# A change to a kernel

A Trainium2 kernel in raw Bass. Each change is traced through the code before it is run; then its result is given, and at the end why.

## The inputs

From the reference program:

~~~python
D_MODEL = 1024
BATCH = 1
SEQ = 512
DEPTH = 1
EPS = 1e-6
A_GROUPS = 8
A_GROUP_DIM = D_MODEL // A_GROUPS
A_WIDTH = A_GROUPS * A_GROUP_DIM
CHUNK = 128
B_HEADS = 8
B_HEAD_DIM = D_MODEL // 16
B_V_DIM = 2 * B_HEAD_DIM
QK_WIDTH = B_HEADS * 2 * B_HEAD_DIM
B_WIDTH = B_HEADS * B_V_DIM
Q_BLOCK = 128
IN_COLS = 2 * A_WIDTH + 2 * QK_WIDTH + B_WIDTH
N_GROUPS = 4
EXPERTS_PER_GROUP = 8
N_EXPERTS = N_GROUPS * EXPERTS_PER_GROUP
TOP_K = 2
D_EXPERT = D_MODEL // 4
MOE_BLOCK = 128
CHUNK_2 = 64
SB_BLOCK = 128
DN_HEADS = 4
DN_DK = 128
DN_DV = 128
DN_CONV = 4
SB_HEADS = 8
SB_DH = 64
DN_WIDTH = DN_HEADS * DN_DV
SB_WIDTH = SB_HEADS * SB_DH
N_BRANCH = 2
A_QKV1 = 2 * DN_HEADS * DN_DK + DN_WIDTH
A_Z1 = A_QKV1 + DN_WIDTH
A_B1 = A_Z1 + DN_HEADS
A_A1 = A_B1 + DN_HEADS
B_QKV1 = A_A1 + 3 * SB_WIDTH
B_Z1 = B_QKV1 + SB_WIDTH
G1 = B_Z1 + N_BRANCH * D_MODEL
PROJ_WIDTH = G1
_drawn_inputs = setup_inputs
def setup_inputs(seed=0):
    out = dict(first_inputs(seed))
    for name, value in second_inputs(seed + 1).items():
        if name != "x":
            out[name + "_2"] = value
    return out
def setup_inputs(seed=0):
    import zlib
    import numpy as np
    out = dict(_drawn_inputs(seed))
    spreads = {}
    factors = {'v_norm_g': 3.841,
     'b_s': 3.051,
     'q_norm_g': 4.395,
     'k_norm_g': 2.943,
     'lambda_k1': 5.281,
     'lambda_q2': 5.657,
     'sub_norm_g': 4.047,
     'b_gate': 3.865,
     'b_rg': 6.009,
     'b_re': 4.889,
     'norm_gain_2': 5.877,
     'b_gate_2': 8.0,
     'dn_out_gain_2': 8.0,
     'sb_q_gain_2': 8.0,
     'sb_k_gain_2': 8.0}
    for name, (base, spread) in spreads.items():
        noise = np.random.default_rng([zlib.crc32(name.encode()), seed]).standard_normal(out[name].shape)
        drawn = base * np.exp(spread * noise) if base else spread * noise
        out[name] = __import__('jax').numpy.asarray(drawn.astype(out[name].dtype))
    for name, factor in factors.items():
        out[name] = (out[name] * factor).astype(out[name].dtype)
    return out
~~~

## The kernel

This version passes the check below. Parts that the changes do not touch are left out, as marked.

~~~python
import collections
from contextlib import ExitStack
import concourse.bass as bass
import concourse.mybir as mybir
F32 = mybir.dt.float32
F32R = mybir.dt.float32r
I32 = mybir.dt.int32
U32 = mybir.dt.uint32
BF16 = mybir.dt.bfloat16
ALU = mybir.AluOpType
ACT = mybir.ActivationFunctionType
AX_X = mybir.AxisListType.X
MUL, ADD, SUB, MAX, MIN = ALU.mult, ALU.add, ALU.subtract, ALU.max, ALU.min
P = 128
BANKS = 8
BANK = 512
EPS = 1e-6
NEG = -1.0e30
class Signal:
    def __init__(self, sem, step=1):
        self.sem, self.step, self.count, self.at, self.counting = sem, step, 0, {}, True
    def mark(self, *event):
        self.count += self.step
        if event:
            assert self.counting or self.at[event] >= self.count, event
            if self.counting:
                self.at[event] = self.count
        return self.sem, self.step
    def also(self, *event):
        if self.counting:
            self.at[event] = self.count
# ... lines 32 to 39 left out
    def wait_ge(self, sem, value):
        if value > self.past.get(sem.name, 0):
            self.past[sem.name] = value
            self.e.wait_ge(sem, value)
# ... lines 44 to 52 left out
        return self
    def __exit__(self, *a):
        return False
class Banks:
    def __init__(self):
        self.of = {}
        self.begin()
    def begin(self):
        self.full, self.inside, self.before = collections.deque(range(BANKS)), [None] * BANKS, {}
    def take(self, key):
        b = self.full.popleft()
        self.before[key], self.inside[b], self.of[key] = self.inside[b], key, b
    def filled(self, key):
        self.full.append(self.of[key])
def build(nc, x, norm1_g, w_in, v_norm_g, w_s, b_s, q_norm_g, k_norm_g, lambda_q1, lambda_k1,
          lambda_q2, lambda_k2, sub_norm_g, w_up_a, w_up_b, w_gate, b_gate, w_out, norm2_g, w_rg,
          b_rg, w_re, b_re, w1, w3, w2, norm_gain_2, w_in_2, b_gate_2, conv_w_2, a_log_2,
          dt_bias_2, dn_out_gain_2, sb_q_gain_2, sb_k_gain_2, w_up_a_2, w_up_b_2, w_out_2, out):
    ctx = ExitStack()
    sem = lambda name: ctx.enter_context(nc.semaphore(name))
    sb = lambda name, shape, dt=F32: ctx.enter_context(nc.sbuf_tensor(name, shape, dt))
    SEQ, D = x.shape[1], x.shape[2]
    NT = SEQ // P
    KD = D // P
    HB = 4
    UNIT = 2048
# ... lines 79 to 82 left out
    NG, NE = w_rg.shape[2], w_re.shape[2]
# ... lines 84 to 88 left out
    PAIRS = NE // 2
    COLS = PAIRS + EXTRA
    assert NE % (2 * NG) == 0 and 2 * CAP == P and COLS <= P
    DH, DK = a_log_2.shape[1], 128
# ... lines 93 to 104 left out
    with nc.sbuf_tensor("w_plain", [P, 2 * NS, UNIT], F32) as w_plain:
# ... lines 106 to 108 left out
    with nc.sbuf_tensor("h_plain", [P, 4, UNIT], F32) as h_plain:
        pass
    hthi = sb("hthi", [P, KD, SEQ], F32R)
    htlo = sb("htlo", [P, KD, SEQ], F32R)
    with nc.sbuf_tensor("y_plain", [P, 2, KD, SEQ], F32) as y_plain:
# ... lines 114 to 117 left out
    W = sb("work", [P, 4, UNIT])
    T = sb("scratch", [P, 5632])
# ... lines 120 to 125 left out
    mask = sb("mask", [P, 2, P], BF16)
    idx = sb("slot_tokens", [P, COLS], U32)
    PS = ctx.enter_context(nc.psum_tensor("PS", [P, BANKS, BANK], F32))
# ... lines 129 to 154 left out
    ident, ones, upper, vcols = const(P), const(P), const(P), const(P)
    level = [const(P) for _ in range(LEVELS)]
    same, causal = const(P), const(P)
    v_at, columns = [0], {}
# ... lines 159 to 161 left out
        columns[name] = vcols[:, at:at + n]
# ... lines 163 to 201 left out
    gq8 = {"q1": small(1), "q2": small(1)}
# ... lines 203 to 223 left out
    units, unit = [], {}
    def matrix(name, src, rows_, c0):
        unit[name] = len(units), rows_ // BANK
# ... lines 227 to 316 left out
    pe, ve, ac, po = (Signal(sem(f"{n}_done")) for n in ("tensor", "vector", "scalar", "pool"))
# ... lines 318 to 331 left out
    bank = Banks()
    def inside(*key):
        return PS[:, bank.of[key] if not pe.counting else 0, :]
    def emptied(key):
        done = ("out", *(key or ()))
        return ve[done] if done in ve.at else ac[done] if done in ac.at else (pe.sem, 0)
# ... lines 338 to 386 left out
    bat = T[0:NB, 3584:3584 + SEQ]
    ZA = m_all[:, 0:UNIT].rearrange("p (c n) -> p c n", c=HB)
    ZB = m_all[:, UNIT:2 * UNIT].rearrange("p (c n) -> p c n", c=HB)
    places = [T[:, n * BANK:(n + 1) * BANK] for n in range(11)]
    places += [W[:, 3, n * BANK:(n + 1) * BANK] for n in range(4)]
    places += [y_plain[:, a, n, :] for a in range(2) for n in range(KD)]
# ... lines 393 to 395 left out
    kd_of = [sets[0][4], places[25], places[26], sets[1][4]]
    qT_of = [sets[0][2], sets[1][2], places[27], places[28]]
    beside_sq = places[24].rearrange("p h n -> p (h n)")
    beside_nat = {"qb": raw[:, 1, :], "kb": raw[:, 2, :]}
    PAUSE = 5
    spread = lambda a, i: bc(by_tile(a, i), [P, DH, DK])
# ... lines 402 to 411 stand in the diff
    offs = {3: 0, 2: P, 1: 3 * P, 0: 6 * P}
    rounds = [((3, 2), 0, 3 * P), ((1,), 3 * P, 3 * P), ((0,), 6 * P, 4 * P)]
    sticks = [(pair, *r) for pair in range(SBH // 2) for r in rounds]
    STICKS, RING, STEEP = len(sticks), 3, 17.0
    SP_ = T[:, 0:4 * 10 * P].rearrange("p (b u n) -> p b u n", b=2, u=2)
    shares = [W[:, 3, 8 * P:14 * P], m_all[:, 0:6 * P], m_all[:, 6 * P:12 * P], W[:, 3, 0:8 * P]]
# ... lines 418 to 426 stand in the diff
        def fresh(*key):
            bank.take(key)
            on.wait_ge(*emptied(bank.before[key]))
            return PS[:, bank.of[key], :]
        def turn(o, i):
            n = i.shape[0]
            return e.transpose(o, i, ident[0:n, 0:n])
        def passes(o, lh, ll, rh, rl, start, stop):
            e.matmul(o, lh, rh, start=start, stop=False)
            e.matmul(o, lh, rl, start=False, stop=False)
            return e.matmul(o, ll, rh, start=False, stop=stop)
        def normalise_by_tile(tag):
            on.wait_ge(*po["ident"])
            for k in range(KD):
                bank.take((tag, k))
            for i in range(NT):
                on.wait_ge(*(ve[tag, "xs", i] if i < NT - 1 else ac[tag, "xs", i]))
                for k in range(KD):
                    if i == 0:
                        on.wait_ge(*emptied(bank.before[tag, k]))
# ... lines 447 to 458 left out
        def router(i):
            of = slice(i * (NG + NE), (i + 1) * (NG + NE))
# ... lines 461 to 468 left out
        def halves(j):
            return (a.rearrange("p (k n) -> p k n", k=HB) for a in split_place(j))
        def part(name, b, kh, turned, hi, lo, ready=None, by_k=None):
            j0, n = unit[name, b]
            j, last = j0 + kh, kh == n - 1
            wh, wl = halves(j)
            for c in range(HB):
                cols, key = slice(c * P, c * P + P), (name, b, c)
# ... lines 477 to 479 left out
                for k in range(HB):
                    kk = kh * HB + k
                    on.wait_ge(*ve["lo", j])
                    if ready:
                        on.wait_ge(*ready)
                    if kh == 0 and k == 0:
                        on.wait_ge(*emptied(bank.before[key]))
                    if by_k:
                        on.wait_ge(*by_k(kk))
# ... lines 489 to 494 left out
                    if k == HB - 1 and last:
                        m.then_inc(*pe.mark(*key))
# ... lines 497 to 499 left out
                    elif k == HB - 1 and c == HB - 1:
                        m.then_inc(*pe.mark("unit", j))
                    yield
        def product(name, b, turned, hi, lo, ready=None, by_k=None, first=0):
# ... lines 504 to 506 left out
        def natural_in_steps(name, b, ready):
            j0, n = unit[name, b]
            parts = [tuple(halves(j0 + kh)) for kh in range(n)]
            kt = n * HB
            for c0 in range(0, HB, 2):
                for c in (c0, c0 + 1):
                    bank.take((name, b, c))
                for kh in range(n):
                    for c in (c0, c0 + 1):
                        cols, key = slice(c * P, c * P + P), (name, b, c)
                        wh, wl = parts[kh]
                        for k in range(HB):
                            kk = kh * HB + k
                            on.wait_ge(*ve["lo", j0 + kh])
                            on.wait_ge(*ready)
                            if kk == 0:
                                on.wait_ge(*emptied(bank.before[key]))
                            m = passes(PS[:, bank.of[key], :], hthi[:, kk, cols], htlo[:, kk, cols], wh[:, k, :],
                                       wl[:, k, :], kk == 0, kk == kt - 1)
                            if kk == kt - 1:
# ... lines 527 to 534 stand in the diff
        ps = fresh("vectors")
        e.transpose(ps[:, 0:P], vrows[:, :], ident).then_inc(*pe.mark("vectors"))
        bank.filled(("vectors",))
        normalise_by_tile("n1")
        h_ready = ve["out", "n1", KD - 1]
        for b in range(2):
            product("va", b, False, hthi, htlo, by_k=lambda k: ve["out", "n1", k])
            if b == 0:
                on.wait_ge(*po["spatial"])
                for half in range(2):
                    ps = fresh("wst", half)
                    for g in range(4):
                        m = turn(ps[:, g * P:g * P + P], wsn[:, half * 4 + g, :])
                    m.then_inc(*pe.mark("wst", half))
                    bank.filled(("wst", half))
                    ps = fresh("bsb", half)
                    on.wait_ge(*po["ones"])
# ... lines 552 to 556 left out
            for g in range(4):
                gg = b * 4 + g
                ps = fresh("z", gg)
                on.wait_ge(*ve["va", b, "normed"])
# ... lines 561 to 566 left out
        def turn_block(tag, b, src, ready):
            on.wait_ge(*ready)
            s = tiles(src)
            for c in range(HB):
                ps = fresh("turned", tag, b, c)
                for i in range(NT):
                    m = turn(ps[:, i * P:i * P + P], s[:, i, c * P:c * P + P])
                m.then_inc(*pe.mark("turned", tag, b, c))
                bank.filled(("turned", tag, b, c))
        def scores(b, n):
            h, i = steps[n]
            w = P * (i + 1)
            for c in range(2):
                ps = fresh("scores", b, n, c)
                on.wait_ge(*ac["out", "turned", "q", b, HB - 1])
                on.wait_ge(*ac["out", "turned", "k", b, HB - 1])
# ... lines 583 to 625 left out
        for half in range(2):
            product("q", half, False, hthi, htlo, h_ready, first=half)
            if half == 0:
# ... lines 629 to 631 left out
                e.matmul(ps[:, 0:1], ones[0:1, :], lam3[0:1, :], start=True, stop=True).then_inc(*pe.mark("nlam"))
# ... lines 633 to 660 left out
        ps = fresh("biases")
# ... lines 662 to 680 left out
        ps = fresh("rank")
# ... lines 682 to 684 left out
        e.matmul(rp, upper, both5, start=True, stop=False, skip_group_check=True)
# ... lines 686 to 690 left out
        ps = fresh("info")
# ... lines 692 to 696 left out
        ps = fresh("info weights")
# ... lines 698 to 733 left out
        def down(m):
            u, j = m % 2, unit["down", m][0]
            w = [raw_place(j + x).rearrange("p (k n) -> p k n", k=2) for x in range(2)]
            for half in range(2):
                ps = fresh("down", m, half)
                cols = slice(half * BANK, half * BANK + BANK)
# ... lines 740 to 766 left out
        with e.If(v):
# ... lines 768 to 771 left out
            for j in range(EXTRA):
# ... lines 773 to 786 left out
                for half in range(2):
                    cols = slice(half * BANK, half * BANK + BANK)
# ... lines 789 to 793 left out
        h_ready = ve["out", "n3", KD - 1]
# ... lines 795 to 809 left out
        ps = fresh("ba")
# ... lines 811 to 815 left out
        ps = fresh("dta")
# ... lines 817 to 821 left out
        ps = fresh("bat")
# ... lines 823 to 830 left out
        ps = fresh("sums")
# ... lines 832 to 861 left out
        def decays(i):
            on.wait_ge(*ve["GR", i])
            ps = fresh("decay", i)
            e.matmul(ps, ones, sets[i % 2][11].rearrange("p h n -> p (h n)"), start=True, stop=True).then_inc(
                *pe.mark("decay", i))
            bank.filled(("decay", i))
        def turn_weighted(i):
            on.wait_ge(*ve["kb", i])
            turn4(i, "kbT", heads(NAT[:, i, NH:2 * NH]))
        def delta_tile(i):
# ... lines 872 to 903 left out
            for c in range(2):
# ... lines 905 to 924 left out
                m.then_inc(*pe.mark(("qS", c), i))
# ... lines 926 to 946 left out
        for n, _ in enumerate(part("zb", 0, 1, True, hthi, htlo, h_ready)):
# ... lines 948 to 950 left out
        chains, beside = [chain(0), chain(1)], beside_steps()
        while chains:
            for c in list(chains):
                if next(c, "end") == "end":
                    chains.remove(c)
# ... lines 956 to 1008 stand in the diff
            on.wait_ge(*ac["out", "turned", "kb", 0, HB - 1])
            for j in blocks:
                o = offs[j] - at
                for u in range(2):
                    R = slice(64 * u, 64 * u + 64)
                    m = e.matmul(z[:, u, o:o + widths[j]], kS[R, pair, j * P:j * P + P], qS[R, pair, j * P:SEQ],
                                 start=len(blocks) == 1, stop=False, skip_group_check=True)
            on.wait_ge(*ve["tri"])
            for j in blocks:
                o = offs[j] - at
                for u in range(2):
                    m = e.matmul(z[:, u, o:o + P], mask[:, 0, :], mask[:, 1, :], start=False, stop=True, skip_group_check=True)
            m.then_inc(*pe.mark("stick", s))
        def stick_rest(s):
            pair, blocks, at, w = sticks[s]
# ... lines 1024 to 1033 left out
        def stick_values(pair):
            b = out_bank(pair)
            on.wait_ge(*(emptied(before[b]) if pair < 2 else ve["out", "stick out", pair - 2]))
            on.wait_ge(*ac["out", "vb", 0, HB - 1])
            for s in (3 * pair + 2, 3 * pair + 1, 3 * pair):
                _, blocks, at, w = sticks[s]
                on.wait_ge(*ac["out", "stick", s])
                for j in reversed(blocks):
                    o = offs[j] - at
                    for u in range(2):
                        h, rows_ = 2 * pair + u, slice(SBD * u, SBD * u + SBD)
                        m = e.matmul(PS[rows_, b, j * P:SEQ], vS[:, j, h * SBD:(h + 1) * SBD],
# ... lines 1046 to 1053 stand in the diff
                stick_scores(s + 2)
            if s and s % 3 == 0:
# ... lines 1056 to 1064 stand in the diff
        for b in range(2):
            product("g2a", b, True, hthi, htlo, h_ready)
        for b in range(2):
            product("u2a", b, True, yhi[:, 0:4, :], ylo[:, 0:4, :], by_k=lambda k: ve["ya2", k])
        for b in range(2):
            product("g2b", b, True, hthi, htlo, h_ready)
        for b in range(2):
            product("u2b", b, True, yhi[:, 4:8, :], ylo[:, 4:8, :], by_k=lambda k: ve["yb2", k])
        for b in range(2):
            product("out", b, False, hthi, htlo, by_k=lambda k: ve["merged2", k])
    def vector(e):
        on = Waits(e)
        tt, ts, stt = e.tensor_tensor, e.tensor_scalar, e.scalar_tensor_tensor
        t_at[0] = TEMPORARIES
        next_unit = [0]
        def settle():
            on.wait_ge(*ve.now())
        def red(o, a, op, neg=False):
            return e.tensor_reduce(o, a, AX_X, op, negate=neg)
        def split():
            j = next_unit[0]
            next_unit[0] += 1
            hi, lo = split_place(j)
            on.wait_ge(*ac["hi", j])
            tt(lo, raw_place(j), as_f32(hi), SUB).then_inc(*ve.mark("lo", j))
        def mean_square(tag, n, count):
            ts(rms_tmp[:, 0:n], stat[tag][0], 1.0 / count, EPS, MUL, ADD).then_inc(*ve.mark("mean", tag))
# ... lines 1092 to 1104 left out
        def normalise(tag, gains, before=()):
# ... lines 1106 to 1110 left out
            for i in range(NT - 1):
                ts(xs[:, i, :], s[:, i, :], r[:, i:i + 1], None, MUL).then_inc(*ve.mark(tag, "xs", i))
# ... lines 1113 to 1115 left out
            for k in range(KD):
                on.wait_ge(*ac["hi", tag, k])
                stt(htlo[:, k, :], inside(tag, k), gains[:, k:k + 1], as_f32(hthi[:, k, :]), MUL,
                    SUB).then_inc(*ve.mark("out", tag, k))
        def group_norm(name, b, tag, dst, squares, width):
# ... lines 1121 to 1127 left out
            tt(d, d, bc(r, [P, n, width]), MUL).then_inc(*ve.mark(name, b, "normed"))
# ... lines 1129 to 1135 left out
        on.wait_ge(*ac["ba hi"])
        tt(wbal, wba, as_f32(wbah), SUB).then_inc(*ve.mark("ba split"))
        for b in range(2):
# ... lines 1139 to 1151 left out
            for g in range(4):
# ... lines 1153 to 1164 left out
                on.wait_ge(*ac["ya hi", gg])
                tt(ylo[:, gg, :], tmp, as_f32(yhi[:, gg, :]), SUB).then_inc(*ve.mark("ya", gg))
# ... lines 1167 to 1303 left out
        def residual(b, c):
            cols = slice(b * BANK, b * BANK + BANK)
# ... lines 1306 to 1418 left out
        cur, step = 0, 1
        while step < NE:
# ... lines 1421 to 1423 left out
            cur, step = 1 - cur, 2 * step
# ... lines 1425 to 1459 left out
        for n in range(2):
            of = slice(n * NT, (n + 1) * NT)
# ... lines 1462 to 1517 left out
        with e.If(v):
# ... lines 1519 to 1521 left out
            for j in range(EXTRA):
# ... lines 1523 to 1533 left out
                for half in range(2):
                    cols = slice(half * BANK, half * BANK + BANK)
# ... lines 1536 to 1600 left out
        for n in range(2):
# ... lines 1602 to 1606 left out
            if n == 0:
                settle()
                ts(r, r, DK ** -0.5, None, MUL).then_inc(*ve.mark())
            settle()
            for i in range(NT):
                v4 = heads(part[:, i, :])
                tt(v4, v4, bc(by_tile(r, i), [P, DH, DK]), MUL).then_inc(*ve.mark())
# ... lines 1614 to 1617 left out
        tt(edl, sums[:, N16:2 * N16], gc, SUB).then_inc(*ve.mark("edl"))
# ... lines 1619 to 1629 left out
        def weigh_turned(i):
# ... lines 1631 to 1633 left out
            tt(Kn, Kn, spread(betaf, i), MUL).then_inc(*ve.mark("kb", i))
            tt(Qn, Qn, spread(egc, i), MUL).then_inc(*ve.mark("qd", i))
        def differences(i):
            dec = sets[i % 2][5]
            on.wait_ge(*pe["decay", i])
            tt(dec, heads(inside("decay", i)), spread(gc, i), SUB).then_inc(*ve.mark("out", "decay", i))
            settle()
            ts(dec, dec, 0.0, None, MIN).then_inc(*ve.mark("dec", i))
        def delta_tile(i):
# ... lines 1643 to 1645 left out
            on.wait_ge(*pe["kk", i])
            on.wait_ge(*ac["decay", i])
            tt(MT, heads(inside("kk", i)), dec, MUL).then_inc(*ve.mark("out", "kk", i))
# ... lines 1649 to 1652 left out
            tt(TT, each(ident), BT, SUB).then_inc(*ve.mark("TT", i, 0))
# ... lines 1654 to 1660 left out
            for l in range(1, LEVELS):
# ... lines 1662 to 1671 left out
                if l < LEVELS - 1:
                    on.wait_ge(*pe[("TI", l), i])
                    settle()
                    tt(TI, TI, heads(inside(("TI", l), i)), SUB).then_inc(*ve.mark("out", ("TI", l), i))
                settle()
                tt(TT, TT, heads(inside(("TT", l), i)), SUB).then_inc(*ve.mark("TT", i, l))
# ... lines 1678 to 1682 left out
            for c in range(2):
                R = slice(64 * c, 64 * c + 64)
                on.wait_ge(*pe[("wS", c), i])
                if c:
                    on.wait_ge(*pe[("qS", 0), i])
                elif i:
                    on.wait_ge(*pe[("qS", 1), i - 1])
# ... lines 1690 to 1694 left out
                on.wait_ge(*pe[("qS", c), i])
# ... lines 1696 to 1700 left out
                ve.also("out", ("kv", c), i)
# ... lines 1702 to 1705 left out
        def chain(first):
            for i in range(first, NT, 2):
                for step in delta_tile(i):
                    while step == "state" and i and i - 1 not in finished:
                        yield
                    yield
                finished.add(i)
                ve.also("finished", i)
        def beside_steps():
# ... lines 1715 to 1721 stand in the diff
                    red(stat[name][0][:, c * SBH:(c + 1) * SBH], beside_sq.rearrange("p (g d) -> p g d", d=SBD),
# ... lines 1723 to 1729 stand in the diff
                d = beside_nat[name].rearrange("p (g d) -> p g d", d=SBD)
                on.wait_ge(*ac["out", name, 0, HB - 1])
# ... lines 1732 to 1738 stand in the diff
            weigh(i)
        for i in range(2):
            weigh_turned(i)
        split()
        for i in range(2):
            differences(i)
        silu_gate("zb", ZB)
        ve.also("tiles clear")
        chains, beside = [chain(0), chain(1)], beside_steps()
        while chains:
            for c in list(chains):
# ... lines 1750 to 1758 stand in the diff
        r = inverse_rms("dout", N16, DK)
        settle()
        for i in range(NT):
# ... lines 1762 to 1783 stand in the diff
            if pair > 1:
                on.wait_ge(*pe["rest", 3 * pair - 4])
            ts(SP_[:, pair % 2, :, at:at + w], stick_banks(s)[:, :, 0:w], STEEP, None, MIN).then_inc(
                *ve.mark("held", s))
        def stick_softplus(s):
            pair, blocks, at, w = sticks[s]
            sp = SP_[:, pair % 2, :, at:at + w]
            on.wait_ge(*ac["log part", s])
            tt(sp, stick_banks(s)[:, :, 0:w], sp, MAX).then_inc(*ve.mark("keep", s))
        def stick_out(pair):
            on.wait_ge(*pe["stick values", pair])
            if pair:
                on.wait_ge(*ac["yb2 hi", pair - 1])
                settle()
            tt(OUT_, PS[:, out_bank(pair), :], ZB[:, pair, :], MUL).then_inc(*ve.mark("out", "stick out", pair))
        def stick_low(pair):
            on.wait_ge(*ac["yb2 hi", pair])
            tt(ylo[:, 4 + pair, :], OUT_, as_f32(yhi[:, 4 + pair, :]), SUB).then_inc(*ve.mark("yb2", pair))
        def stick_clear(pair):
# ... lines 1803 to 1821 stand in the diff
            if s > 3 and s % 3 == 1:
                stick_out(s // 3 - 1)
        stick_out(SBH // 2 - 1)
        stick_low(SBH // 2 - 1)
        ve.also("stick end")
        for b in range(2):
# ... lines 1828 to 1841 left out
        for b in range(2):
# ... lines 1843 to 1845 left out
            for c in range(HB):
                cols = slice(b * BANK, b * BANK + BANK)
                on.wait_ge(*pe["out", b, c])
                on.wait_ge(*x2_got["all"])
                tt(xw[:, c, cols], inside("out", b, c), xw[:, c, cols], ADD).then_inc(*ve.mark("result", b, c))
                ve.also("out", "out", b, c)
    def scalar(e):
        on = Waits(e)
        next_unit, table = [0], [None]
        def settle():
            on.wait_ge(*ac.now())
# ... lines 1857 to 1868 left out
        def split():
            j = next_unit[0]
            next_unit[0] += 1
            hi, _ = split_place(j)
            on.wait_ge(*raw_got[raw_slot[j]][j])
            if split_prior[j] is not None:
                on.wait_ge(*pe["unit", split_prior[j]])
            act(hi, raw_place(j), ACT.Copy).then_inc(*ac.mark("hi", j))
# ... lines 1877 to 1882 left out
        def normalise(tag, gains, ready, before=()):
            s = tiles(m_all[:, :])
            use(LOGS)
            for i in range(NT):
                on.wait_ge(*ready(i))
# ... lines 1888 to 1896 left out
            for k in range(KD):
                on.wait_ge(*pe[tag, k])
                act(hthi[:, k, :], inside(tag, k), ACT.Copy, scale=gains[:, k:k + 1]).then_inc(*ac.mark("hi", tag, k))
        def natural_block(name, b, dst, squares, free=()):
            for c in range(HB):
                o = tiles(dst)[:, c, :]
                on.wait_ge(*pe[name, b, c])
                for f in free:
                    on.wait_ge(*f)
                act(o, inside(name, b, c), ACT.Copy).then_inc(*ac.mark("out", name, b, c))
                if squares is not None:
                    settle()
                    act(tiles(squares)[:, c, :], o, ACT.Square).then_inc(*ac.mark())
            ac.also("squares", name, b)
# ... lines 1911 to 1917 left out
        act(wbah, wba, ACT.Copy).then_inc(*ac.mark("ba hi"))
# ... lines 1919 to 1948 left out
        def turn_block(tag, b, dst, gain, free):
            d = dst.rearrange("p (c n) -> p c n", c=HB)
            for c in range(HB):
                on.wait_ge(*pe["turned", tag, b, c])
                for f in free:
                    on.wait_ge(*f)
                act(d[:, c, :], inside("turned", tag, b, c), ACT.Copy, scale=gain).then_inc(
                    *ac.mark("out", "turned", tag, b, c))
# ... lines 1957 to 2192 left out
        act(beta, ba[:, :, 0:DH], ACT.Sigmoid).then_inc(*ac.mark("beta"))
# ... lines 2194 to 2200 left out
        act(ea, dta[:, DH:], ACT.Exp).then_inc(*ac.mark("softplus"))
# ... lines 2202 to 2233 left out
        def delta_tile(i):
# ... lines 2235 to 2252 left out
            for c in range(2):
# ... lines 2254 to 2260 left out
                on.wait_ge(*pe[("qS", c), i])
                act(Vn[R], heads(inside(("qS", c), i))[R], ACT.Copy).then_inc(*ac.mark("out", ("qS", c), i))
                yield
        finished = set()
        def chain(first):
            for i in range(first, NT, 2):
                for step in delta_tile(i):
                    while step == "state" and i and i - 1 not in finished:
                        yield
                    yield
                finished.add(i)
        def beside_steps():
            before = None
            for name in ("qb", "kb"):
# ... lines 2275 to 2281 stand in the diff
                    if before:
                        on.wait_ge(*ve[before])
                    else:
                        on.wait_ge(*ve["lo", LATE - 2])
                        on.wait_ge(*ve["tiles clear"])
                    before = "sums", name, c
# ... lines 2288 to 2298 stand in the diff
            turn_keys(i)
        split()
        for i in range(2):
            weighted(i)
        free = lambda c: ve["out", "za", 0, HB - 2 + c]
        silu_gate("zb", free, range(HB - 1))
# ... lines 2305 to 2307 left out
        chains, beside = [chain(0), chain(1)], beside_steps()
        while chains:
            for c in list(chains):
                if next(c, "end") == "end":
                    chains.remove(c)
                next(beside, None)
        for _ in beside:
            pass
# ... lines 2316 to 2329 stand in the diff
            on.wait_ge(*ve["held", s])
            act(sp, sp, ACT.Exp).then_inc(*ac.mark())
            settle()
            act(sp, sp, ACT.Ln, bias=1.0).then_inc(*ac.mark("log part", s))
        def stick_shares(s):
            pair, blocks, at, w = sticks[s]
            on.wait_ge(*pe["rest", s])
            if s // 3 >= (2 if s % 3 == 0 else 1):
                on.wait_ge(*pe["stick values", s // 3 - (2 if s % 3 == 0 else 1)])
            act(shares_of(s)[:, :, 0:w], stick_banks(s)[:, :, 0:w], ACT.Exp).then_inc(*ac.mark("out", "stick", s))
        def stick_high(pair):
# ... lines 2341 to 2346 stand in the diff
            if s > 3 and s % 3 == 1:
# ... lines 2348 to 2354 stand in the diff
        for b in range(2):
            split()
        gates("g2b", bg2, KD, [ve["first merged"]])
        for k in range(KD):
            ac.also("merged2", "gate", k)
        merge_second(1, "merged2", pe["g2b", 1, HB - 1])
        split()
        split()
    def gpsimd(e):
        on = Waits(e)
        def settle():
            on.wait_ge(*po.now())
        e.memset(ident, 0.0).then_inc(*po.mark())
        settle()
        e.affine_select(out=ident, in_=ident, compare_op=ALU.not_equal, fill=1.0, base=0, pattern=[[-1, P]],
                        channel_multiplier=1).then_inc(*po.mark("ident"))
        settle()
        e.memset(ones, 1.0).then_inc(*po.mark("ones"))
        settle()
        e.affine_select(out=upper, in_=ones, compare_op=ALU.is_gt, fill=0.0, base=0, pattern=[[1, P]],
                        channel_multiplier=-1).then_inc(*po.mark("upper"))
# ... lines 2376 to 2418 left out
        with e.If(v):
# ... lines 2420 to 2423 left out
            for j in range(EXTRA):
                if j:
                    more.wait_ge(*ov_y[j - 1])
                of = idx[:, PAIRS + j:PAIRS + j + 1]
# ... lines 2428 to 2439 left out
    def sync(e):
        on = Waits(e)
        def load(j):
# ... lines 2443 to 2456 left out
            elif MOE <= prior < TWO:
                on.wait_ge(*pe["unit", prior])
            elif prior < LATE <= j and s:
                on.wait_ge(*pe["turned", "kb" if s == 2 else "qb", 0, HB - 1])
            else:
                on.wait_ge(*ve["lo", prior])
# ... lines 2463 to 2525 left out
        for b in range(2):
            for c in range(HB):
                cols = slice(b * BANK, b * BANK + BANK)
# ... lines 2529 to 2559 left out
def kernel(**inputs):
# ... lines 2561 to 2565 left out
    for name in INPUTS:
        a = np.ascontiguousarray(inputs[name])
        arrays[f"in_{name}"] = a
        args.append(nc.dram_tensor(f"in_{name}", a.shape, mybir.dt.from_np(a.dtype),
                                   kind="ExternalInput").ap())
    shape = inputs["x"].shape
    args.append(nc.dram_tensor("result", shape, F32, kind="ExternalOutput").ap())
# ... lines 2573 to 2575 left out
~~~

## The check

Each version is built for the chip and then run in the instruction-level simulator with its race detector on. The run must end, and the outputs must be finite and agree with the reference within bounds. A version can fail by a data race, a semaphore race, a deadlock, NaN or inf, wrong values, a read of memory that it has not written, or a refusal by the build. The simulator fills memory that was never written with NaN and refuses most reads of bytes that still belong to an earlier tile.

## Change 1, to the kernel above

~~~diff
--- before.py
+++ after.py
@@ -402,10 +402,9 @@
     each = lambda a: a.unsqueeze(1).broadcast_to([P, DH, P])
     O = NAT[:, :, 2 * NH:3 * NH]
     sq_out = T[:, 0:UNIT]
-    tmp2 = T[:, UNIT:UNIT + 2 * BANK].rearrange("p (u n) -> p u n", u=2)
+    tmp2 = T[:, 2 * UNIT:2 * UNIT + 2 * BANK].rearrange("p (u n) -> p u n", u=2)
     SQ2 = T[:, 0:UNIT]
-    qS = W[:, 1, :].rearrange("p (c n) -> p c n", c=HB)
-    kS = W[:, 2, :].rearrange("p (c n) -> p c n", c=HB)
+    qS, kS = y_plain[:, 0, HB:, :], y_plain[:, 1, HB:, :]
     vS = tiles(W[:, 0, :])
     tri, nones = level[0], level[1]
     widths = [SEQ - P * j for j in range(NT)]
@@ -418,9 +417,13 @@
     shares = [a.rearrange("p (u n) -> p u n", u=2) for a in shares]
     shares_of = lambda s: shares[s // 3 % 2 if s % 3 == 0 else 1 + s % 3]
     OUT_ = T[:, 40 * P:40 * P + BANK]
-    stick_banks = lambda s: PS[:, 2 * (s % RING):2 * (s % RING) + 2, :]
-    out_bank = lambda pair: 2 * RING + pair % 2
+    claims = {n: n for n in range(BANKS)}
     before = dict.fromkeys(range(BANKS))
+    ring_banks = lambda s: sorted(claims[2 * (s % RING) + u] for u in range(2))
+    out_bank = lambda pair: claims[2 * RING + pair % 2]
+    def stick_banks(s):
+        a, b = ring_banks(s)
+        return PS[:, a:b + 1:b - a, :]
     TEMPORARIES = t_at[0]
     def tensor(e):
         on = Waits(e)
@@ -527,8 +530,9 @@
                                 m.then_inc(*pe.mark(*key))
                                 bank.filled(key)
                                 if c == HB - 1:
-                                    for unit_ in range(n):
-                                        pe.also("unit", j0 + unit_)
+                                    pe.also("unit", j0 + kh)
+                            elif c == HB - 1 and k == HB - 1:
+                                m.then_inc(*pe.mark("unit", j0 + kh))
                             yield
         on.wait_ge(*vec_got["all"])
         on.wait_ge(*po["ident"])
@@ -956,53 +960,43 @@
                 next(beside, None)
         for _ in beside:
             pass
-        def delta_output():
+        def turn_output(h):
             on.wait_ge(*ve["O"])
-            for h in range(DH):
-                ps = fresh("ya2", h)
-                for i in range(NT):
-                    m = turn(ps[:, i * P:i * P + P], O[:, i, h * DK:h * DK + DK])
-                m.then_inc(*pe.mark("ya2", h))
-                bank.filled(("ya2", h))
-        def product_around(name, b, hi, lo, ready, early):
-            j0, n = unit[name, b]
-            for c in range(HB):
-                bank.take((name, b, c))
-            for kh in range(2):
-                j = j0 + kh
-                wh, wl = halves(j)
-                for c in range(HB):
-                    key = name, b, c
-                    on.wait_ge(*ve["lo", j])
-                    on.wait_ge(*ready)
-                    if kh == 0:
-                        on.wait_ge(*emptied(bank.before[key]))
-                    for k in range(HB):
-                        kk, cols = kh * HB + k, slice(c * P, c * P + P)
-                        m = passes(PS[:, bank.of[key], :], hi[:, kk, cols], lo[:, kk, cols], wh[:, k, :],
-                                   wl[:, k, :], kk == 0, kk == KD - 1)
-                    if kh:
-                        m.then_inc(*pe.mark(*key))
-                        bank.filled(key)
-                    elif c == HB - 1:
-                        m.then_inc(*pe.mark("unit", j))
-                if kh == 0:
-                    early()
-            pe.also("unit", j)
-        product_around("vb", 0, hthi, htlo, h_ready, delta_output)
-        for name in ("qb", "kb"):
-            turn_block(name, 0, beside_nat[name], ve[name, 0, "normed"])
-        for n in range(BANKS):
-            bank.take(("claimed", n))
-            before[bank.of["claimed", n]] = bank.before["claimed", n]
+            ps = fresh("ya2", h)
+            for i in range(NT):
+                m = turn(ps[:, i * P:i * P + P], O[:, i, h * DK:h * DK + DK])
+            m.then_inc(*pe.mark("ya2", h))
+            bank.filled(("ya2", h))
+        def value_columns(kh, c):
+            j, key = unit["vb", 0][0] + kh, ("vb", 0, c)
+            wh, wl = halves(j)
+            on.wait_ge(*ve["lo", j])
+            if kh == 0:
+                on.wait_ge(*emptied(bank.before[key]))
+            for k in range(HB):
+                kk, cols = kh * HB + k, slice(c * P, c * P + P)
+                m = passes(PS[:, bank.of[key], :], hthi[:, kk, cols], htlo[:, kk, cols], wh[:, k, :], wl[:, k, :],
+                           kk == 0, kk == KD - 1)
+            if kh:
+                m.then_inc(*pe.mark(*key))
+                bank.filled(key)
+                if c == HB - 1:
+                    pe.also("unit", j)
+            elif c == HB - 1:
+                m.then_inc(*pe.mark("unit", j))
+        def claim(first, last):
+            for n in range(first, last):
+                bank.take(("claimed", n))
+                claims[n] = bank.of["claimed", n]
+                before[claims[n]] = bank.before["claimed", n]
         def stick_scores(s):
             pair, blocks, at, w = sticks[s]
             z = stick_banks(s)
             if len(blocks) > 1:
                 on.wait_ge(*ve["cleared", pair])
             elif s < RING:
-                for u in range(2):
-                    on.wait_ge(*emptied(before[2 * s + u]))
+                for b in ring_banks(s):
+                    on.wait_ge(*emptied(before[b]))
             else:
                 on.wait_ge(*ac["out", "stick", s - RING])
             on.wait_ge(*ac["out", "turned", "qb", 0, HB - 1])
@@ -1046,8 +1040,27 @@
                                      shares_of(s)[:, u, o:o + widths[j]], start=j == 0, stop=j == NT - 1,
                                      skip_group_check=True)
             m.then_inc(*pe.mark("stick values", pair))
+        turn_block("qb", 0, beside_nat["qb"], ve["qb", 0, "normed"])
+        for c in range(HB):
+            bank.take(("vb", 0, c))
+        value_columns(0, 0)
+        value_columns(0, 1)
+        value_columns(0, 2)
+        turn_block("kb", 0, beside_nat["kb"], ve["kb", 0, "normed"])
+        value_columns(0, 3)
+        claim(0, 2)
         stick_scores(0)
+        value_columns(1, 0)
+        turn_output(0)
+        turn_output(1)
+        value_columns(1, 1)
+        turn_output(2)
+        turn_output(3)
+        value_columns(1, 2)
+        claim(2, 4)
         stick_scores(1)
+        value_columns(1, 3)
+        claim(4, BANKS)
         for s in range(STICKS):
             stick_rest(s)
             if s + 2 < STICKS:
@@ -1056,9 +1069,9 @@
                 stick_values(s // 3 - 1)
         stick_values(SBH // 2 - 1)
         for s in range(STICKS - RING, STICKS):
-            for u in range(2):
-                bank.inside[2 * (s % RING) + u] = "stick", s
-                bank.full.append(2 * (s % RING) + u)
+            for b in ring_banks(s):
+                bank.inside[b] = "stick", s
+                bank.full.append(b)
         for pair in (SBH // 2 - 2, SBH // 2 - 1):
             bank.inside[out_bank(pair)] = "stick out", pair
             bank.full.append(out_bank(pair))
@@ -1715,7 +1728,7 @@
             for name in ("qb", "kb"):
                 for c in range(HB):
                     for step in range(HB if c % 2 else 3 * HB):
-                        if name == "qb" and c == 0 and step == HB:
+                        if name == "qb" and c == 0 and step == HB or c == 2 and step == 2 * HB + 1:
                             split()
                         yield
                     on.wait_ge(*ac["squares", name, c])
@@ -1723,7 +1736,6 @@
                         ADD).then_inc(*ve.mark("sums", name, c))
                 settle()
                 mean_square(name, 32, SBD)
-                split()
                 yield
                 r = inverse_root(name, 32)
                 settle()
@@ -1732,7 +1744,8 @@
                 tt(d, d, bc(r, [P, 32, SBD]), MUL).then_inc(*ve.mark(name, 0, "normed"))
                 for _ in range(PAUSE - 1):
                     yield
-                split()
+                if name == "qb":
+                    split()
                 for _ in range(PAUSE):
                     yield
         for i in range(2):
@@ -1750,9 +1763,17 @@
                 if next(c, "end") == "end":
                     chains.remove(c)
                 next(beside, None)
+        ve.also("chains")
         for _ in beside:
             pass
-        ve.also("chains")
+        split()
+        on.wait_ge(*pe["turned", "qb", 0, 0])
+        settle()
+        tt(tri, upper, ones, SUB).then_inc(*ve.mark())
+        settle()
+        ts(mask[:, 1, :], tri, -NEG, None, MUL).then_inc(*ve.mark())
+        e.tensor_copy(mask[:, 0, :], ident).then_inc(*ve.mark())
+        ts(nones, ones, -1.0, None, MUL).then_inc(*ve.mark("tri"))
         on.wait_ge(*ac["o squares"])
         red(stat["dout"][0], sq_out.rearrange("p (g d) -> p g d", d=DK), ADD).then_inc(*ve.mark())
         settle()
@@ -1762,22 +1783,14 @@
             v4 = heads(O[:, i, :])
             tt(v4, v4, bc(by_tile(r, i), [P, DH, DK]), MUL).then_inc(*ve.mark())
         ve.also("O")
-        for h in range(DH):
+        def output(h):
             on.wait_ge(*pe["ya2", h])
             if h > 1:
                 on.wait_ge(*ve["ya2", h - 2])
             stt(tmp2[:, h % 2, :], inside("ya2", h), dng, ZA[:, h, :], MUL, MUL).then_inc(*ve.mark("out", "ya2", h))
+        def output_low(h):
             on.wait_ge(*ac["ya2 hi", h])
             tt(ylo[:, h, :], tmp2[:, h % 2, :], as_f32(yhi[:, h, :]), SUB).then_inc(*ve.mark("ya2", h))
-        ve.also("delta out")
-        split()
-        on.wait_ge(*pe["turned", "kb", 0, HB - 1])
-        settle()
-        tt(tri, upper, ones, SUB).then_inc(*ve.mark())
-        settle()
-        ts(mask[:, 1, :], tri, -NEG, None, MUL).then_inc(*ve.mark())
-        e.tensor_copy(mask[:, 0, :], ident).then_inc(*ve.mark())
-        ts(nones, ones, -1.0, None, MUL).then_inc(*ve.mark("tri"))
         def stick_held(s):
             pair, blocks, at, w = sticks[s]
             on.wait_ge(*pe["stick", s])
@@ -1803,19 +1816,30 @@
             if pair:
                 on.wait_ge(*ac["out", "stick", 3 * pair - 3])
             else:
-                for u in range(2):
-                    on.wait_ge(*emptied(before[u]))
+                for b in ring_banks(0):
+                    on.wait_ge(*emptied(before[b]))
             e.memset(stick_banks(0)[:, :, 0:3 * P], 0.0).then_inc(*ve.mark("cleared", pair))
         stick_clear(0)
         stick_held(0)
+        output(0)
+        output(1)
+        output_low(0)
+        stick_softplus(0)
+        output_low(1)
+        output(2)
+        output(3)
+        output_low(2)
+        output_low(3)
+        ve.also("delta out")
         stick_held(1)
         for s in range(STICKS):
-            stick_softplus(s)
+            if s:
+                stick_softplus(s)
             if s > 4 and s % 3 == 2:
                 stick_low(s // 3 - 1)
             if 0 < s < STICKS - 1:
                 stick_held(s + 1)
-            if s == 1:
+            if s in (5, 8):
                 split()
             if s % 3 == 1 and s // 3 + 1 < SBH // 2:
                 stick_clear(s // 3 + 1)
@@ -2275,7 +2299,7 @@
                 dst = tiles(beside_nat[name])
                 for c in range(HB):
                     for step in range((HB if c % 2 else 3 * HB) - 1):
-                        if name == "qb" and c == 0 and step == HB:
+                        if name == "qb" and c == 0 and step == HB or c == 2 and step == 2 * HB:
                             split()
                         yield
                     on.wait_ge(*pe[name, 0, c])
@@ -2288,11 +2312,11 @@
                     act(beside_sq, inside(name, 0, c), ACT.Square).then_inc(*ac.mark("squares", name, c))
                     act(dst[:, c, :], inside(name, 0, c), ACT.Copy).then_inc(*ac.mark("out", name, 0, c))
                     yield
-                split()
                 root(name, 32)
                 for _ in range(PAUSE):
                     yield
-                split()
+                if name == "qb":
+                    split()
                 for _ in range(PAUSE):
                     yield
         for i in range(2):
@@ -2316,14 +2340,13 @@
         settle()
         on.wait_ge(*ve["chains"])
         act(tiles(sq_out), O, ACT.Square).then_inc(*ac.mark("o squares"))
+        turn_block("qb", 0, qS.rearrange("p c n -> p (c n)"), gq8["q2"], [ve["chains"]])
+        split()
         root("dout", N16)
-        for h in range(DH):
+        turn_block("kb", 0, kS.rearrange("p c n -> p (c n)"), columns["k2"], [ve["chains"]])
+        def output_high(h):
             on.wait_ge(*ve["out", "ya2", h])
             act(yhi[:, h, :], tmp2[:, h % 2, :], ACT.Copy).then_inc(*ac.mark("ya2 hi", h))
-        natural_block("vb", 0, W[:, 0, :], None, [pe["ya2", DH - 1]])
-        turn_block("qb", 0, W[:, 1, :], gq8["q2"], [pe["ya2", DH - 1]])
-        split()
-        turn_block("kb", 0, W[:, 2, :], columns["k2"], [pe["ya2", DH - 1]])
         def stick_log(s):
             pair, blocks, at, w = sticks[s]
             sp = SP_[:, pair % 2, :, at:at + w]
@@ -2341,6 +2364,9 @@
             on.wait_ge(*ve["out", "stick out", pair])
             act(yhi[:, 4 + pair, :], OUT_, ACT.Copy).then_inc(*ac.mark("yb2 hi", pair))
         stick_log(0)
+        for h in range(DH):
+            output_high(h)
+        natural_block("vb", 0, W[:, 0, :], None, [pe["ya2", DH - 1]])
         stick_log(1)
         for s in range(STICKS):
             stick_shares(s)
@@ -2348,7 +2374,7 @@
                 stick_high(s // 3 - 1)
             if s + 2 < STICKS:
                 stick_log(s + 2)
-            if s == 0:
+            if s in (4, 7):
                 split()
         stick_high(SBH // 2 - 1)
         gates("g2a", bg2, 0, [pe["stick values", SBH // 2 - 1]])
~~~

### Trace

1. Hunks in order.
 - Aliases: `tmp2` moves to T[:, 4096:5120]; `qS`, `kS` move from W to `y_plain[:, 0, HB:]` and `y_plain[:, 1, HB:]`.
 - `claims`, `ring_banks`, `out_bank`, `stick_banks`: the stick PSUM banks become the ones the rotation hands out.
 - `natural_in_steps`: the first unit is marked earlier.
 - Tensor queue: `product_around` becomes `value_columns`; `turn_output(h)` and `claim` appear; the order is qb turns, vb first halves, kb turns, `stick_scores(0)`, vb second halves interleaved with the ya2 turns, and `stick_scores(1)`.
 - End of sticks: the ring banks are returned through `ring_banks`.
 - Vector: `split()` calls move, "chains" is marked earlier, the mask block moves up, output is cut into `output` and `output_low`, and these go after `stick_held(0)`.
 - Scalar: `split()` calls move, `turn_block` goes before the output copies, and `output_high` and `natural_block("vb")` go after `stick_log(0)`.

2. Does `tmp2` at T[:, 4096:5120] collide? `OUT_` starts at 5120. `SP_` with b=1 covers 2560:5120, so it overlaps `tmp2`. Its first write there is `stick_held(3)`, issued in the vector loop at s=2; its wait on `pe["stick", 3]` follows `ve["cleared", 1]`, marked after `output_low(3)`. `output_low(3)` waited on `ac["ya2 hi", 3]`, the scalar's last read. Pair 0 uses 0:2560 only. No collision.

3. Do `qS` and `kS` meet other data? They are places 17..20 and 25..28. `beside_sq` is place 24, outside both. `kd_of` uses places 25 and 26 and `qT_of` places 27 and 28, read by the tensor engine for "kv" and "qk", ahead of "qS"; the scalar itself waited on `pe[("qS", c), i]` in the chains, and it also waits on `ve["chains"]`. Whether `yhi`/`ylo` alias `y_plain` stands in lines left out. If they do, `yhi[:, 4 + pair]` lands on `qS[:, pair]`, but `stick_high(pair)` waits on "stick out", which follows `pe["stick values", pair]`, queued behind that pair's scores. Closed either way.

4. Do the split counts agree? Vector before: 5 in the beside steps, 1 after delta out, 1 at s == 1, so 7. After: qb c0, qb c2 step 9, after qb normed, kb c2 step 9, after the chains, s 5 and 8, so 7. Scalar after: qb c0, qb c2 step 8, qb tail, kb c2, after `turn_block("qb")`, s 4 and 7, also 7. Every hi has its lo in the same order. Slot and prior numbers are left out.

5. Is the early unit mark sound? The `elif` fires at kh=0, c=3, k=3; in the c0=2 pair no later matmul reads part kh=0. Matmuls complete in program order according to the Trainium skill's TensorE page, so the mark covers every reader.

6. Are `stick_banks` slices right? `a:b + 1:b - a` names elements a and b for any a < b. `stick_scores(0)` comes after `claim(0, 2)`, and `stick_scores(1)` after `claim(2, 4)`, so `claims` is filled before use.

7. Bank rotation by hand. The old code took all 8 banks after balanced takes and fills, so the deque holds 8 where this block starts; call them a..h in order.
 - `turn_block("qb")`: takes a, b, c, d and appends each: e f g h a b c d.
 - `bank.take(("vb", 0, c))` for four c: e, f, g, h become vb 0..3: a b c d remain.
 - `value_columns(0, ...)` fills none, since `bank.filled(key)` is under `if kh`.
 - `turn_block("kb")`: a, b, c, d taken and appended: a b c d.
 - `claim(0, 2)`: a, b go: c d.
 - `value_columns(1, 0)`: e filled: c d e.
 - `turn_output(0)`: takes c, which held turned kb 2: d e c.
 - `turn_output(1)`: takes d, which held turned kb 3: e c d.
 - `value_columns(1, 1)`: f filled: e c d f.
 - `turn_output(2)`: takes e, whose `inside` is ("vb", 0, 0).

8. What does `turn_output(2)` wait for? `fresh` runs `on.wait_ge(*emptied(bank.before[key]))`, where `bank.before[key]` is ("vb", 0, 0). That event is marked by `natural_block` as `ac.mark("out", name, b, c)`; the use of `ac["out", "vb", 0, HB - 1]` in `stick_values` confirms the engine. So the tensor queue stops until the scalar has copied vb column 0 out of bank e.

9. When does the scalar copy it? New order: `stick_log(0)`, then `for h in range(DH): output_high(h)`, then `natural_block("vb", 0, W[:, 0, :], None, [pe["ya2", DH - 1]])`. `natural_block` loops `for f in free: on.wait_ge(*f)` for c=0 too, so the copy of column 0 waits on `pe["ya2", 3]`. That increment belongs to `turn_output(3)`, behind `turn_output(2)` on the tensor queue.

10. Is there a second edge? `output_high(2)` waits on `ve["out", "ya2", 2]`; vector `output(2)` waits on `pe["ya2", 2]`, the transpose just blocked. The scalar therefore stops even before `natural_block`. Could the tensor wait be skipped by `past`? The scalar's tensor-visible marks so far reach only the kb turns; "out vb 0 0" is numbered after the `output_high` marks, so its value is larger and the wait is issued. Could another bank have been handed out? `popleft` is FIFO and c went behind e after `turn_output(0)`, so no.

11. Does the queue get that far? `turn_block("qb")` waits for normed. `value_columns(0, c)` waits for the first vb lo, split in kb c2. `stick_scores(0)` waits for the kb and qb copies, the masks and `cleared`, which needs only the banks of turned kb 0 and 1. No printed wait among these needs anything from behind `turn_output(2)`. If something earlier stalled, it would still be a hang.

12. Remaining places. `stick_shares(1)` overwrites m_all columns 768:1536, part of ZA; it follows `output_high(3)`, which waits on `ve["out", "ya2", 3]`, the last ZA read. The mask writes wait on `pe["turned", "qb", 0, 0]`, past the chains on the tensor queue. Neither is a fault.

13. Weighing. The one fault is certain on every schedule: tensor `turn_output(2)` waits for the scalar to empty vb column 0; the scalar, in order, waits for ya2 2 (and ya2 3 for that copy); the vector waits for ya2 2. These three queues should stop for ever, before any output is finished. The forecast is a deadlock.

Verdict before the run: it deadlocks (chance of passing: 4 in 100).

### Result

The version deadlocked.

~~~text
DeadlockException: Deadlock detected!
simulate(): machine quiescent with 42 timeline(s) still parked — deadlock:
  core 0 I-10991: parked on SemWait { wait: SyncWait { sync_type: semaphore, id: 101, ant_name: Some("vector_done"), wait_mode: sem_ge_imm, wait_value: Some(953), wait_reg: None }, receive_overhead_ns: 8 }
  core 0 I-11518: parked on SemWait { wait: SyncWait { sync_type: semaphore, id: 96, ant_name: Some("barrier_Pool_Activation_PE_DVE_SP_gather"), wait_mode: sem_ge_imm, wait_value: Some(4), wait_reg: None }, receive_overhead_ns: 8 }
  core 0 I-622: parked on SemWait { wait: SyncWait { sync_type: semaphore, id: 101, ant_name: Some("vector_done"), wait_mode: sem_ge_imm, wait_value: Some(972), wait_reg: None }, receive_overhead_ns: 0 }
  core 0 I-6292: parked on SemWait { wait: SyncWait { sync_type: semaphore, id: 102, ant_name: Some("scalar_done"), wait_mode: sem_ge_imm, wait_value: Some(597), wait_reg: None }, receive_overhead_ns: 29 }
[cut]
~~~

## Trying a fix

Steps 7 to 10 found it: vector_done 953 fits scalar's wait for `output(2)`; 972, nineteen marks later, fits the `lo` split at s = 5; scalar_done 597 is likely tensor's vb column 0 wait. The list is cut. Returning vb banks after the ya2 turns breaks the cycle and keeps the interleaving.

~~~diff
--- before.py
+++ after.py
@@ -980,5 +980,4 @@
             if kh:
                 m.then_inc(*pe.mark(*key))
-                bank.filled(key)
                 if c == HB - 1:
                     pe.also("unit", j)
@@ -1061,4 +1060,6 @@
         stick_scores(1)
         value_columns(1, 3)
+        for c in range(HB):
+            bank.filled(("vb", 0, c))
         claim(4, BANKS)
         for s in range(STICKS):
~~~

The ya2 turns now alternate between banks c and d; turns 2 and 3 wait only for `output(0)` and `output(1)`. `claim(2, 4)` takes c and d, and `claim(4, BANKS)` takes the four vb banks, leaving none over. `stick_scores(1)` waits for outputs 2 and 3, which need nothing behind it. The aliases of `qS` and `kS`, and the moved splits against left-out loads, could still hide a race, but their waits look ordered. Chance of passing: 82 in 100.

The patched version passed the check.

The pass confirms that returning the vb banks after the ya2 turns breaks the circular wait. It does not show whose wait `scalar_done` 597 was, and the patched version was not run on a chip. The patch cures the fault and keeps the interleaving. It gives up early reuse of the vb banks: `claim(2, 4)` takes c and d, so `stick_scores(1)` waits for `output(2)` and `output(3)`.

## Why change 1 failed

A bank may go back to the deque before its copy only if that copy waits, directly or through its queue, neither for the next taker nor for anything queued behind that taker. The rule comes from the code's waits. `product_around` kept it by running `early()`, with the ya2 turns, before any vb bank was filled. A chip would hang too (not run): the Trainium skill's hang page lists unsatisfiable semaphore waits as a cause.

The trace in hindsight. The forecast was right, and steps 7 to 10 decided it; they hold on a recount. Step 1 shortens the tensor order, since `value_columns(0, 3)` comes after the kb turns and `value_columns(1, 3)` after `stick_scores(1)`. Step 13's "before any output is finished" can hold only of the kernel's result: `output_low(0)` and `output_low(1)` run before the vector queue stops at `output(2)`. Step 11's "split in kb c2" is a guess, because the unit numbering is in left-out lines, and step 3 leaves the `yhi`/`ylo` aliasing open for the same reason. The first result alone confirms a deadlock; the distance between the two vector counts fits the predicted scalar wait, and the patched version's pass is consistent with the cause.

To carry over. When transposes are interleaved with products in a rotating PSUM pool, run the deque by hand and check that no bank handed out awaits a copy which itself waits, directly or on its in-order queue, for the instruction taking that bank or for work queued behind it.
